# A change to a kernel

A Trainium2 kernel in Tile for eight cores. Each change is traced through the code before it is run; then its result is given, and at the end why.

## The inputs

From the reference program:

~~~python
D_MODEL = 1024
BATCH = 1
SEQ = 256
DEPTH = 2
CTX_LEN = 256
GRID_W = 64
ATTN_WIDTH = D_MODEL // 2
RWKV_WIDTH = D_MODEL - ATTN_WIDTH
ATTN_QK_DIM = 64
ATTN_V_DIM = 2 * ATTN_QK_DIM
ATTN_HEADS = ATTN_WIDTH // ATTN_V_DIM
ROPE_THETA = 10000.0
Q_BLOCK = 128
SUBLN_EPS = 1e-5
RWKV_HEAD = 64
RWKV_HEADS = RWKV_WIDTH // RWKV_HEAD
DECAY_LORA = 32
AAA_LORA = 32
MV_LORA = 32
GATE_LORA = 96
LNX_EPS = 64e-5
IN_SIZES = (ATTN_WIDTH, ATTN_WIDTH, ATTN_WIDTH,
            RWKV_WIDTH, RWKV_WIDTH, RWKV_WIDTH,
            2 * DECAY_LORA, 2 * AAA_LORA, GATE_LORA)
N_IN = sum(IN_SIZES)
D_FF = 2816
N_EXPERTS = 8
TOP_K = 2
D_FF_EXPERT = 3584
NORM_EPS = 1e-6
kernel_name = "hybrid_diffattn_rwkv7_moe_dit"
~~~

The reference program's inputs, by name, type and shape, before any split over the cores:

~~~text
x: bfloat16 [1, 256, 1024]
c: bfloat16 [1, 1024]
ctx: bfloat16 [1, 256, 1024]
c_ctx: bfloat16 [1024]
ada_w: bfloat16 [2, 1024, 6144]
ada_b: bfloat16 [2, 6144]
norm1_g: bfloat16 [2, 1024]
norm2_g: bfloat16 [2, 1024]
w_in: bfloat16 [2, 1024, 3296]
w_out: bfloat16 [2, 1024, 1024]
diff_lambda: bfloat16 [2, 4, 64]
subln_g: bfloat16 [2, 128]
rwkv_mu: bfloat16 [2, 3, 2, 512]
rwkv_w0: bfloat16 [2, 2, 512]
rwkv_w2: bfloat16 [2, 2, 32, 512]
rwkv_a0: bfloat16 [2, 2, 512]
rwkv_a2: bfloat16 [2, 2, 32, 512]
rwkv_v0: bfloat16 [1, 512]
rwkv_v1: bfloat16 [1, 512, 32]
rwkv_v2: bfloat16 [1, 32, 512]
rwkv_g2: bfloat16 [2, 96, 512]
rwkv_k_k: bfloat16 [2, 512]
rwkv_k_a: bfloat16 [2, 512]
rwkv_r_k: bfloat16 [2, 512]
lnx_w: bfloat16 [2, 512]
lnx_b: bfloat16 [2, 512]
ffn_w1: bfloat16 [1, 1024, 2816]
ffn_w3: bfloat16 [1, 1024, 2816]
ffn_w2: bfloat16 [1, 2816, 1024]
router_w: bfloat16 [1, 1024, 8]
exp_w1: bfloat16 [1, 8, 1024, 3584]
exp_w3: bfloat16 [1, 8, 1024, 3584]
exp_w2: bfloat16 [1, 8, 3584, 1024]
final_g: bfloat16 [1024]
~~~

## The kernel

This version passes the check below. Parts that the changes do not touch are left out, as marked.

~~~python
import contextlib
import math
import ml_dtypes
import numpy as np
import concourse.bass as bass
from concourse import mybir
BF = mybir.dt.bfloat16
HF = mybir.dt.float16
F32 = mybir.dt.float32
F32R = mybir.dt.float32r
I32 = mybir.dt.int32
A = mybir.AluOpType
F = mybir.ActivationFunctionType
AX = mybir.AxisListType
GROUPS = [list(range(8))]
KAPPA = -math.exp(-0.5)
HEADS8 = ("core_a", "core_b", "hbm")
def input_shard_spec():
    s = HEADS8
    return {
        "rwkv_w0": (None, None, s),
        "rwkv_w2": (None, None, None, s),
        "rwkv_a0": (None, None, s),
        "rwkv_a2": (None, None, None, s),
        "rwkv_v0": (None, s),
        "rwkv_v2": (None, None, s),
        "rwkv_g2": (None, None, s),
        "rwkv_k_k": (None, s),
        "rwkv_k_a": (None, s),
        "rwkv_r_k": (None, s),
        "lnx_w": (None, s),
        "lnx_b": (None, s),
        "ffn_w1": (None, None, s),
        "ffn_w3": (None, None, s),
        "ffn_w2": (None, s, None),
# ... lines 36 to 39 left out
def _tables():
    p = np.arange(128)
    P, Q = np.meshgrid(p, p, indexing="ij")
    chunk = (P // 64) == (Q // 64)
    blk = (P // 16) == (Q // 16)
    lt, le, gt, ge = P < Q, P <= Q, P > Q, P >= Q
    mfull = np.stack([np.stack([lt & chunk, le & chunk]), np.stack([gt & chunk, ge & chunk])])
    m16t = np.stack([lt & blk, gt & blk])
    m16 = np.stack([gt & blk, lt & blk])
    ml = np.stack([gt & chunk & ~blk, lt & chunk & ~blk])
    ident = np.eye(128)
    rot = np.zeros((128, 128))
    for b in range(0, 128, 32):
        for j in range(16):
            rot[b + j + 16, b + j] = -1.0
# ... lines 55 to 69 stand in the diff
    ]
    bft = np.concatenate([c.astype(np.float32) for c in cols], axis=1)
    inv = 10000.0 ** (-np.arange(0, 32, 2, dtype=np.float32) / 32)
    t = np.arange(256)
    row, col = (t // 64).astype(np.float32), (t % 64).astype(np.float32)
# ... lines 75 to 82 stand in the diff
    def __init__(self, tc, ins, outs):
        self.tc, self.nc, self.ins, self.out = tc, tc.nc, ins, outs[0]
        self.n = 0
        self.stack = contextlib.ExitStack()
    def T(self, pool, shape, dt, tag, bufs=None):
        self.n += 1
        key = (getattr(pool, "name", id(pool)), tag)
        kw = {} if bufs is None else {"bufs": bufs}
        return pool.tile(list(shape), dt, name=f"{tag}_{self.n}", tag=tag, **kw)
    def PS(self, tag, shape=(128, 512), dt=F32, bufs=None):
        bufs = {"n0": 3, "n1": 3}.get(tag, bufs)
        return self.T(self.psum, shape, dt, tag, bufs)
    def exchange(self, out, in_, sems=1, **kw):
        tc = self.tc
        with tc.collective(replica_groups=GROUPS, shared_outs=[out], sems=1) as cc:
            (s,) = cc.sems
            inc = cc.remote_dma_broadcast_einops(out, in_, remote_sem=s, **kw)
            cc.wait_inc(s, inc, acquire=[out])
    def gather(self, out, in_):
        self.exchange(out, in_, repeat="R p f -> S p R f")
    def a2a(self, out, in_):
        self.exchange(out, in_, rearrange="R P S F -> S P R F")
    def newton(self, pool, src, rows, n, scale, eps, floor=None):
# ... lines 106 to 111 left out
        if floor is None:
            v.tensor_scalar(out=X, in0=src, scalar1=scale, scalar2=eps, op0=A.mult, op1=A.add)
        else:
            v.tensor_scalar(out=X, in0=src, scalar1=scale, scalar2=floor, op0=A.mult, op1=A.max)
# ... lines 116 to 122 left out
    def rsqrt_bcast(self, pool, stat_mms, ntok, ncol, scale, eps, floor=None, tag="n0"):
        nc = self.nc
        st = self.PS(tag)
        for j in range(ncol):
            pairs = stat_mms(j)
            for i, (l, r) in enumerate(pairs):
                nc.tensor.matmul(st[:ntok, j : j + 1], lhsT=l, rhs=r, start=i == 0, stop=i == len(pairs) - 1)
        y = self.newton(pool, st[:ntok, 0:ncol], ntok, ncol, scale, eps, floor)
        dg = self.T(pool, [128, ncol, ntok], F32R, f"dg{ncol}_{ntok}", 1)
        for j in range(ncol):
            nc.vector.tensor_scalar(out=dg[:ntok, j, :], in0=self.idf[:ntok, 0:ntok], scalar1=y[:ntok, j : j + 1], scalar2=None, op0=A.mult)
        b = self.PS(tag)
        nc.tensor.matmul(b[:, 0 : ncol * ntok], lhsT=self.onesr[:ntok, :], rhs=dg[:ntok].rearrange("p a b -> p (a b)"), start=True, stop=True)
        return b
    def run(self):
        tc = self.tc
        with tc.sbuf_pool(name="per", bufs=1) as per:
            self.per = per
            with tc.psum_pool(name="ps", bufs=2) as psum:
                self.psum = psum
                with tc.sbuf_pool(name="ffn", bufs=1) as self.ffnp:
                    with tc.sbuf_pool(name="l0", bufs=1) as self.wp:
                        adap = tc.sbuf_pool(name="adap", bufs=1, side="right")
                        self.adap = adap.__enter__()
                        with tc.sbuf_pool(name="emb", bufs=1) as self.emb:
                            self.setup()
                        def between():
                            self.setup2()
                            adap.__exit__(None, None, None)
                            self.wl1 = self.enter(tc.sbuf_pool(name="wl1", bufs=1, side="right"))
                            self.load_layer1()
                        with tc.sbuf_pool(name="m0", bufs=1) as pool:
                            rcv, na = self.mixer(0, pool, between)
                            self.wout(0, pool, rcv, na)
                    self.ewp = self.enter(tc.sbuf_pool(name="ewp", bufs=1, side="right"))
                    self.expert_prefetch()
                    self.layer0()
                self.layer1()
            self.moe()
            self.combine()
# ... lines 163 to 170 stand in the diff
        pid = nc.sync.partition_id()
# ... lines 172 to 258 stand in the diff
        mu = ph[:, 0:12].rearrange("p (j a) -> p j a", a=2)
        v.tensor_tensor(out=der[:, 0:6], in0=mu[:, :, 0], in1=mu[:, :, 1], op=A.add)
        v.tensor_scalar(out=der[:, 0:6], in0=der[:, 0:6], scalar1=-1.0, scalar2=1.0, op0=A.mult, op1=A.add)
        v.tensor_scalar(out=der[:, 6:10], in0=pc[:, 58:62], scalar1=0.5, scalar2=None, op0=A.mult)
        v.tensor_scalar(out=der[:, 10:12], in0=ph[:, 14:16], scalar1=0.5, scalar2=None, op0=A.mult)
        v.tensor_scalar(out=der[:, 12:14], in0=ph[:, 14:16], scalar1=-0.5, scalar2=1.0, op0=A.mult, op1=A.add)
        v.tensor_scalar(out=der[:, 14:15], in0=ph[:, 18:19], scalar1=0.5, scalar2=None, op0=A.mult)
        li = [0.8 - 0.6 * math.exp(-0.3 * l) for l in range(2)]
        for l in range(2):
            v.tensor_scalar(out=der[:, 16 + l : 17 + l], in0=pc[:, 56 + l : 57 + l], scalar1=1.0 - li[l], scalar2=None, op0=A.mult)
# ... lines 269 to 278 stand in the diff
        nlam = T(per, [128, 2], F32, "nlam")
        lsv = ls[:].rearrange("p (l a) -> p l a", a=2)
        v.tensor_tensor(out=nlam[:], in0=lsv[:, :, 1], in1=lsv[:, :, 0], op=A.subtract)
# ... lines 282 to 321 stand in the diff
        mv = pc[:, 62:70].rearrange("p (a q) -> p a q", a=2)
        dv = T(self.adap, [128, 4, 96], HF, "dv")
        c0v = T(self.adap, [128, 4], F32, "c0v")
        v.tensor_tensor(out=c0v[:], in0=mv[:, 0, :], in1=mv[:, 1, :], op=A.add)
        v.tensor_scalar(out=c0v[:], in0=c0v[:], scalar1=-1.0, scalar2=1.0, op0=A.mult, op1=A.add)
        for j, co in enumerate((c0v[:], mv[:, 0, :], mv[:, 1, :])):
            nc.gpsimd.tensor_tensor(out=dv[:, :, 32 * j : 32 * j + 32], in0=v1[:], in1=co.unsqueeze(2).to_broadcast([128, 4, 32]), op=A.mult)
        wvt = T(self.adap, [128, 4, 128], BF, "wvt")
        tp = self.PS("pj", (128, 512), BF)
        for q in range(4):
            nc.tensor.transpose(tp[:, q * 128 : q * 128 + 128], wvr[:, q * 128 : q * 128 + 128], self.idb)
        nc.scalar.copy(out=wvt[:].rearrange("p q n -> p (q n)"), in_=tp[:])
        ep = self.PS("pj")
        for q in range(4):
            nc.tensor.matmul(ep[:, 0:96], lhsT=wvt[:, q, :], rhs=dv[:, q, :], start=q == 0, stop=q == 3)
        nc.scalar.copy(out=pay2[:, 20:68].bitcast(HF), in_=ep[:, 0:96])
        self.gather(rc2[:], pay2[:])
        for j in range(4):
            v.tensor_tensor(
                out=M[:, 0, 2:6].rearrange("p t k s -> p (t k) s").rearrange("p (r j) s -> p r j s", j=4)[:, :, j, :],
                in0=rc2[:, :, 2 * j : 2 * j + 2],
                in1=ab[:, 16:48].rearrange("p (r j) -> p r j", j=4)[:, :, j].unsqueeze(2).to_broadcast([128, 8, 2]),
                op=A.add,
            )
        for j in range(6):
            v.tensor_tensor(
                out=M[:, 1].rearrange("p t k s -> p (t k) s").rearrange("p (r j) s -> p r j s", j=6)[:, :, j, :],
                in0=rc2[:, :, 8 + 2 * j : 10 + 2 * j],
                in1=ab[:, 48:96].rearrange("p (r j) -> p r j", j=6)[:, :, j].unsqueeze(2).to_broadcast([128, 8, 2]),
                op=A.add,
            )
        em = T(self.per, [128, 8, 96], HF, "em")
        nc.gpsimd.tensor_copy(out=em[:], in_=rc2[:, :, 20:68].bitcast(HF))
        self.em = em
        self.coef(0, 1)
# ... lines 357 to 363 stand in the diff
    def expert_prefetch(self):
        self.ew = [self.ins[f"exp_w{i}"][0, 0] for i in (1, 3, 2)]
        self.ew1 = []
        self.msnd = self.T(self.ewp, [128, 8, 8, 32], BF, "msnd")
        for f in range(5):
            w = self.T(self.ewp, [128, 8, 512], BF, f"ew1_{f}")
            self.load(w[:], self.ew[0].rearrange("(k p) n -> p k n", p=128)[:, :, f * 512 : f * 512 + 512])
            self.ew1.append(w)
    def coef(self, l, which):
        nc = self.nc
        M, g = self.M, (self.g1, self.g2)[which]
        a = self.T(self.per, [128, 8, 2], F32, f"coef{l}{which}")
        nc.vector.tensor_scalar(out=a[:], in0=M[:, l, 3 * which + 1], scalar1=1.0, scalar2=None, op0=A.add)
        nc.vector.tensor_tensor(out=a[:], in0=a[:], in1=g[:, 8 * l : 8 * l + 8].unsqueeze(2).to_broadcast([128, 8, 2]), op=A.mult)
        self.AB[l, which] = (a, M[:, l, 3 * which])
    def modmm(self, sc, ada, t0, nt, dst):
        nc = self.nc
        ps = self.PS("pj")
        for j in range(nt):
            for k in range(8):
# ... lines 384 to 427 stand in the diff
        junk = T(self.emb, [128, 1024], BF, "junk", 2)
        for i in range(4):
            nc.scalar.activation(out=junk[:], in_=xall[:, i, :], func=F.Square, accum_out=ss[:, i : i + 1])
        rs = self.newton(self.emb, ss[:], 128, 4, 1.0 / 1024, 1e-6)
        xnT = T(self.emb, [128, 8, 512], HF, "xnT")
        for i in range(4):
            xn = T(self.emb, [128, 1024], HF, "xn", 2)
            nc.vector.tensor_scalar(out=xn[:], in0=xall[:, i, :], scalar1=rs[:, i : i + 1], scalar2=None, op0=A.mult)
            tp = self.PS(f"n{i % 2}", (128, 8, 128), HF)
            for k in range(8):
                nc.tensor.transpose(tp[:, k, :], xn[:, k * 128 : k * 128 + 128], self.idh)
            if i % 2:
                nc.vector.tensor_copy(out=xnT[:, :, i * 128 : i * 128 + 128], in_=tp[:])
            else:
# ... lines 442 to 450 stand in the diff
        tp = self.PS("n0", (128, 8, 64), BF)
        for k in range(8):
# ... lines 453 to 458 stand in the diff
        w = self.win[l]
        wt = (lambda k: w[:, k, c0 : c0 + m]) if c0 >= 0 else (lambda k: self.em[:, k, :])
        if halves:
            for s in range(2):
                for k in range(8):
                    nc.tensor.matmul(ps[64 * s : 64 * s + m, 0:256], lhsT=wt(k), rhs=self.h(k, s), start=k == 0, stop=k == 7)
        else:
            for k in range(8):
                nc.tensor.matmul(ps[:m, lo:512], lhsT=wt(k), rhs=self.hall(k) if lo == 0 else self.h(k, 1), start=k == 0, stop=k == 7)
        return ps
    def attn_proj(self, l, st):
        nc, wk, T = self.nc, self.wk, self.T
        v = nc.vector
        ps = self.proj(l, 0, 128)
        if l == 0:
            nc.scalar.copy(out=st["qT"][:, 0:256], in_=ps[0:64, 0:256])
        nc.scalar.copy(out=st["kT"][:, 0:256], in_=ps[64:128, 0:256])
        qk = T(wk, [128, 256], HF, "qk")
        nc.scalar.copy(out=qk[:], in_=ps[:, 256:512])
        rp = self.PS("pj")
        nc.tensor.matmul(rp[:, 0:256], lhsT=self.rotm, rhs=qk[:], start=True, stop=True)
        t1 = T(wk, [128, 256], F32, "rt1")
        t2 = T(wk, [128, 256], F32, "rt2")
        v.tensor_tensor(out=t1[:], in0=ps[:, 256:512], in1=self.cos, op=A.mult)
        v.tensor_tensor(out=t2[:], in0=rp[:, 0:256], in1=self.sin, op=A.mult)
        nc.gpsimd.tensor_tensor(out=st["qT"][:, 256:512], in0=t1[0:64], in1=t2[0:64], op=A.add)
        nc.gpsimd.tensor_tensor(out=st["kT"][:, 256:512], in0=t1[64:128], in1=t2[64:128], op=A.add)
# ... lines 486 to 488 left out
        nc.scalar.copy(out=vT[:], in_=vp[:])
        yield
        tp = self.PS("pj", (128, 512), HF)
        for i in range(4):
            nc.tensor.transpose(tp[:, i * 128 : i * 128 + 128], vT[:, i * 128 : i * 128 + 128], self.idh)
        nc.scalar.copy(out=st["V"][:], in_=tp[:])
        yield
    def attn(self, l, st, s, snd):
        nc, wk, T = self.nc, self.wk, self.T
# ... lines 498 to 500 left out
        for i in range(2):
            qi = 2 * s + i
            sp = self.PS("pj")
            nc.tensor.matmul(sp[:, 0 : nk * 128], lhsT=st["qT"][:, qi * 128 : qi * 128 + 128], rhs=st["kT"][:, 0 : nk * 128], start=True, stop=True)
            mx = T(wk, [128, 1], F32, "amx", 2)
            v.tensor_reduce(out=mx[:], in_=sp[:, 0 : nk * 128], axis=AX.X, op=A.max)
# ... lines 507 to 509 left out
            nc.scalar.activation(out=pr[:, 0 : nk * 128], in_=sp[:, 0 : nk * 128], func=F.Exp, scale=0.125, bias=mx[:], accum_out=sm[:])
            v.reciprocal(out=sm[:], in_=sm[:])
            dg = T(wk, [128, 128], HF, "adg", 2)
            v.tensor_scalar(out=dg[:], in0=self.idf, scalar1=sm[:], scalar2=None, op0=A.mult)
            yield
            tp = self.PS("pj")
# ... lines 516 to 518 left out
            nc.scalar.copy(out=pt[:, 0 : nk * 128], in_=tp[:, 0 : nk * 128])
            yield
            op = self.PS("pj")
            for j in range(nk):
                nc.tensor.matmul(op[:, 0:128], lhsT=st["V"][:, j, :], rhs=pt[:, j * 128 : j * 128 + 128], start=j == 0, stop=j == nk - 1)
            nc.scalar.copy(out=snd[:, 4 * i : 4 * i + 4, off : off + 32], in_=op[:, 0:128].rearrange("p (r t) -> p r t", t=32))
            yield
    def mix(self, ps, rows, l, j, dst, lo=0, hi=512):
        nc, ph, der = self.nc, self.ph, self.der
        c = 6 * l + 2 * j
        nc.scalar.activation(out=dst[:, lo:hi], in_=ps[:rows, lo:hi], func=F.Copy, scale=der[:rows, 3 * l + j : 3 * l + j + 1])
        d3 = dst[:, lo:hi].rearrange("p (s t) -> p s t", t=256)
        p3 = ps[:rows, lo:hi].rearrange("p (s t) -> p s t", t=256)
        nc.vector.scalar_tensor_tensor(out=d3[:, :, 1:256], in0=p3[:, :, 0:255], scalar=ph[:rows, c : c + 1], in1=d3[:, :, 1:256], op0=A.mult, op1=A.add)
        nc.vector.scalar_tensor_tensor(out=d3[:, :, 0:255], in0=p3[:, :, 1:256], scalar=ph[:rows, c + 1 : c + 2], in1=d3[:, :, 0:255], op0=A.mult, op1=A.add)
    def rwkv_prep(self, l, R):
        nc, wk, T = self.nc, self.wk, self.T
        v, ph, der = nc.vector, self.ph, self.der
# ... lines 537 to 539 left out
        def W(tag, dt=F32, rows=128, n=512):
            return T(wk, [rows, n], dt, tag, 1)
        psl = self.proj(l, 448, 128)
        lo = W("lo", HF)
        nc.scalar.activation(out=lo[0:64, :], in_=psl[0:64, :], func=F.Tanh)
        v.tensor_copy(out=lo[64:128, :], in_=psl[64:128, :])
        psk = self.proj(l, 256, 128)
        lp = [self.PS("n0"), self.PS("n1")]
        for j in range(2):
            nc.tensor.matmul(lp[j][:], lhsT=self.lora[l][:, 128 * j : 128 * j + 128], rhs=lo[:], start=True, stop=True)
        sg, tha = W("sg"), W("tha")
        nc.scalar.activation(out=sg[:], in_=lp[0][:], func=F.Tanh, scale=0.5, bias=der[:, 6 + l : 7 + l])
        k = W("k")
        self.mix(psk, 128, l, 1, k)
        nc.scalar.activation(out=tha[:], in_=lp[1][:], func=F.Tanh, scale=0.5, bias=der[:, 8 + l : 9 + l])
        v.tensor_scalar(out=sg[:], in0=sg[:], scalar1=0.5, scalar2=0.5, op0=A.mult, op1=A.add)
        E = W("E")
        v.tensor_tensor_scan(out=E[0:64, :], data0=self.smask[0:64, :], data1=sg[0:64, :], initial=0.0, op0=A.mult, op1=A.add)
        v.tensor_tensor_scan(out=E[64:128, ::-1], data0=self.smask[64:128, ::-1], data1=sg[64:128, ::-1], initial=0.0, op0=A.mult, op1=A.add)
        sq = W("sq", BF)
        nc.scalar.activation(out=sq[:], in_=k[:], func=F.Square, scale=ph[:, 12 + l : 13 + l])
        g.tensor_tensor(out=sg[:], in0=E[:], in1=sg[:], op=A.subtract)
        sB = self.rsqrt_bcast(wk, lambda j: [(sq[:, j * 128 : j * 128 + 128], self.onesb[:, 0:1])], 128, 4, 0.5, None, floor=1e-24)
        e1, e2, e3 = W("e1"), W("e2"), W("e3")
        nc.scalar.activation(out=e3[:], in_=E[:], func=F.Exp, scale=-KAPPA)
        nc.scalar.activation(out=e2[:], in_=E[:], func=F.Exp, scale=KAPPA)
        nc.scalar.activation(out=e1[:], in_=sg[:], func=F.Exp, scale=KAPPA)
# ... lines 567 to 570 left out
        pcb = PC[:].unsqueeze(2).to_broadcast([128, 8, 64])
        dPC = T(wk, [128, 8, 64], F32, "dPC")
        kd, kk = W("kd"), W("kk")
        fa = W("fa")
# ... lines 575 to 577 left out
        bT, kT = W("bT", F32R), W("kT_", F32R)
        bh, kh, ah = W("bh", HF), W("kh", HF), W("ah", HF)
        v.tensor_tensor(out=kT[:], in0=kd[:], in1=e3[:], op=A.mult)
        g.tensor_tensor(out=c64(kh[:]), in0=c64(kT[:]), in1=pcb, op=A.mult)
        v.scalar_tensor_tensor(out=kk[:], in0=k[:], scalar=ph[:, 12 + l : 13 + l], in1=sB[:], op0=A.mult, op1=A.mult)
# ... lines 583 to 585 left out
        nc.scalar.copy(out=q4(ah[:]), in_=AR[:, :, 0, :])
# ... lines 587 to 591 left out
        vv = W("vv", F32, 128, 256)
        self.mix(psv, 128, l, 2, vv, 0, 256)
        if l == 0:
            g.tensor_copy(out=self.vfirst[:], in_=vv[:])
        else:
            pvm = self.proj(l, -1, 96)
            vm = W("vm", HF, 96)
# ... lines 599 to 601 left out
            nc.scalar.copy(out=m3[0:32], in_=p3[0:32])
            nc.scalar.copy(out=m3[32:64, :, 1:256], in_=p3[32:64, :, 0:255])
            nc.scalar.copy(out=m3[64:96, :, 0:255], in_=p3[64:96, :, 1:256])
            vg = self.PS("pj")
            for s in range(2):
                nc.tensor.matmul(vg[64 * s : 64 * s + 64, 0:256], lhsT=self.v2[:], rhs=vm[:, 256 * s : 256 * s + 256], start=True, stop=True)
            sv, dvv = W("sv", F32, 128, 256), W("dvv", F32, 128, 256)
            nc.scalar.activation(out=sv[:], in_=vg[:, 0:256], func=F.Tanh, scale=0.5, bias=der[:, 14:15])
            g.tensor_tensor(out=dvv[:], in0=self.vfirst[:], in1=vv[:], op=A.subtract)
# ... lines 611 to 613 left out
        nc.scalar.copy(out=vb[:], in_=vv[:])
# ... lines 615 to 625 left out
        V = T(wk, [128, 2, 2, 64], HF, "Vt")
# ... lines 627 to 629 left out
        nc.scalar.copy(out=V[:].rearrange("p i s k -> p (i s k)"), in_=tp[:])
# ... lines 631 to 636 left out
    def rwkv_seg(self, l, s, need_y, R):
        nc, wk, T = self.nc, self.wk, self.T
        v = nc.vector
        mm = nc.tensor.matmul
        V, AR = R["V"], R["AR"]
# ... lines 642 to 658 left out
        rb = T(wk, [128, 2, 2, 128], HF, "rb", 2) if need_y else None
# ... lines 660 to 684 left out
        nc.scalar.copy(out=Rt[:, :, :, 0, :].rearrange("p d i k -> p i d k"), in_=tp[:, :, 0:128].rearrange("p i (d k) -> p i d k", d=2))
        nc.scalar.copy(out=BK[:].rearrange("p i b k -> p i (b k)"), in_=tp[:, :, 128:384])
# ... lines 687 to 692 left out
        nc.scalar.copy(out=Rt[:, :, :, 1, :], in_=av[:, 0:256].rearrange("p (d i k) -> p d i k", d=2, i=2))
# ... lines 694 to 724 left out
        M = T(wk, [128, 4, 128], HF, "Mm", 2)
        nc.scalar.copy(out=cat(M), in_=ps[:])
# ... lines 727 to 740 left out
        nc.scalar.copy(out=cat(R2), in_=step(R1, R1)[:])
# ... lines 742 to 746 left out
        WU = T(wk, [128, 2, 2, 2, 64], HF, "WU", 2)
        pw = ps[:].rearrange("p (d i a k) -> p d i a k", d=2, i=2, a=2)
        nc.scalar.copy(out=WU[:, 0].rearrange("p i d k -> p d i k"), in_=pw[:, :, :, 0, :])
# ... lines 750 to 785 left out
        for st in range(4 * s, 4 * s + 4 - last):
# ... lines 787 to 794 left out
        nc.scalar.copy(out=Sc[0:64, b, :], in_=S[0:64, b, :])
        nc.vector.tensor_copy(out=Sc[64:128, b, :], in_=S[64:128, b, :][:, ::-1, :])
    def rwkv_out(self, l, R, snd, off):
        nc, wk, T = self.nc, self.wk, self.T
# ... lines 799 to 804 left out
        V = R["V"]
        for s in segs:
            WU, ak, rb = R["seg", s]
# ... lines 808 to 821 left out
        nc.scalar.copy(out=rk[:], in_=gp[:, 256 : 256 + n])
        ga = T(wk, [128, n, 64], F32, "yga")
        nc.scalar.copy(out=ga[:].rearrange("p q k -> p (q k)"), in_=gp[:, 0 : 64 * n])
# ... lines 825 to 851 left out
        nc.scalar.copy(out=snd[:, :, off : off + 32], in_=tp[:].rearrange("p (r t) -> p r t", t=32))
    def mixer(self, l, pool, between=None):
        nc, T = self.nc, self.T
# ... lines 855 to 858 left out
        st = dict(qT=T(pool, [64, 512], HF, "qT"), kT=T(pool, [64, 512], HF, "kT"), V=T(pool, [128, 4, 128], HF, "Vat"))
        R = {}
# ... lines 861 to 881 left out
    def wout(self, l, pool, rcv, na):
        nc, T = self.nc, self.T
# ... lines 884 to 896 left out
        rb = self.rsqrt_bcast(pool, lambda j: [(sqf[:, j * 128 : j * 128 + 128], self.onesb[:, 0:1])], 128, nb, 1.0 / 128, 1e-5)
# ... lines 898 to 919 left out
    def norm(self, pool, na, a, b, out, tag="n0"):
        nc, T = self.nc, self.T
# ... lines 922 to 926 left out
        rb = self.rsqrt_bcast(pool, lambda j: [(sq[:, k, :], self.onesb[:, 0:1]) for k in range(8)], na, 1, 1.0 / 1024, 1e-6, tag=tag)
# ... lines 928 to 933 left out
    def layer0(self):
        nc, tc, T = self.nc, self.tc, self.T
        with tc.sbuf_pool(name="f0", bufs=1) as pool:
# ... lines 937 to 940 left out
            f1, f3, f2 = self.ffn
            g = T(pool, [128, 3, 512], HF, "fg")
            for f in range(3):
                m = 128 if f < 2 else 96
                pa, pb = self.PS("n0"), self.PS("n1")
# ... lines 946 to 948 left out
                th = T(pool, [128, 512], F32, "fth", 2)
# ... lines 950 to 966 left out
        T = self.T
# ... lines 968 to 978 left out
    def moe(self):
        tc, nc, T = self.tc, self.nc, self.T
        with tc.sbuf_pool(name="moe", bufs=1) as mp, tc.psum_pool(name="mps", bufs=1) as psum:
# ... lines 982 to 1023 left out
            cb = T(mp, [128, 2], F32, "cmb")
# ... lines 1025 to 1040 left out
        nc, T, tc, snd = self.nc, self.T, self.tc, self.snd
# ... lines 1042 to 1061 left out
    def expert_load(self, f):
        T, mp = self.T, self.mp
        a1, a3, a2 = self.ew
# ... lines 1065 to 1074 left out
    def experts(self, ps_, htm, PM, PW, snd):
        nc, T, mp = self.nc, self.T, self.mp
# ... lines 1077 to 1083 left out
        nc.scalar.copy(out=PT[:], in_=tp[:])
# ... lines 1085 to 1092 left out
        for f in range(7):
# ... lines 1094 to 1097 left out
            pa, pb = self.PS("g", bufs=4), self.PS("g", bufs=4)
# ... lines 1099 to 1101 left out
            th = T(mp, [128, 512], F32, "eth", 2)
# ... lines 1103 to 1115 left out
        nc.scalar.copy(out=ys[:, 0:512], in_=y[0][:])
        v.tensor_copy(out=ys[:, 512:1024], in_=y[1][:])
        for k in range(8):
            op = self.PS("g", bufs=4)
            mm(op[:, 0:256], lhsT=ys[:, k * 128 : k * 128 + 128], rhs=PT[:], start=True, stop=True)
            src = op[:, 0:256].rearrange("p (r t) -> p r t", r=8)
# ... lines 1122 to 1125 left out
~~~

## The check

Each version is built for the chip and then run in the instruction-level simulator with its race detector on. The run must end, and the outputs must be finite and agree with the reference within bounds. A version can fail by a data race, a semaphore race, a deadlock, NaN or inf, wrong values, a read of memory that it has not written, or a refusal by the build. The simulator fills memory that was never written with NaN and refuses most reads of bytes that still belong to an earlier tile. Tile gives a tile its slot at its first write; tiles of one tag take their slots in the order in which the code first writes them, while other ready work may be reordered; a deadlock over slots is found when the kernel is built. The race detector takes semaphore waits and drains, with what follows from them, as order. Queue order serves between TensorE's matmuls and transposes, except in the row-tile case below; on another engine it does not order a compute instruction's write after an earlier compute instruction's read, whatever the distance. It also counts as data races, when nothing orders them, two engines on one PSUM bank and 32-partition quadrant, reads included; two matmuls from different row tiles of one tiling mode into one bank and quadrant; and two Pool instructions in which different Q7 cores both read or both write the same 16 partitions, the cores being counted from each operand's start partition. A wait on an engine's compute instruction covers its earlier compute instructions. Most reads of SBUF or PSUM bytes last written under another tensor's name are refused, padding included.

## Change 1, to the kernel above

~~~diff
--- before.py
+++ after.py
@@ -55,15 +55,11 @@
             rot[b + j, b + j + 16] = 1.0
     tri = (P < Q).astype(float)
     iota = np.broadcast_to(np.arange(256), (128, 256))
-    smask = np.ones((128, 512))
-    smask[:64, 0::64] = 0.0
-    smask[64:, 63::64] = 0.0
     cols = [
         mfull.transpose(2, 0, 1, 3).reshape(128, 512),
         m16t.transpose(1, 0, 2).reshape(128, 256),
         m16.transpose(1, 0, 2).reshape(128, 256),
         ml.transpose(1, 0, 2).reshape(128, 256),
-        ident,
         rot,
         tri,
         iota,
@@ -75,8 +71,8 @@
     dims = np.arange(64)
     ang = np.where((dims < 32)[:, None], row[None, :], col[None, :]) * inv[dims % 16][:, None]
     cos, sin = np.cos(ang), np.sin(ang)
-    f32t = np.concatenate([np.tile(cos, (2, 1)), np.tile(sin, (2, 1)), smask, ident, ident[:, :64] + ident[:, 64:]], axis=1)
-    return bft.astype(ml_dtypes.bfloat16), f32t.astype(np.float32)
+    f32t = np.concatenate([np.tile(cos, (2, 1)), np.tile(sin, (2, 1))], axis=1)
+    return bft.astype(ml_dtypes.bfloat16), f32t.astype(np.float32), ident.astype(ml_dtypes.bfloat16)
 def kernel(tc, ins, outs):
     Kernel(tc, ins, outs).run()
 class Kernel:
@@ -163,8 +159,14 @@
             self.stack.close()
     def enter(self, cm):
         return self.stack.enter_context(cm)
-    def load(self, out, in_):
-        self.nc.sync.dma_start(out=out, in_=in_)
+    def load(self, out, in_, after=None):
+        i = self.nc.sync.dma_start(out=out, in_=in_)
+        if after is not None:
+            self.after(i, after)
+        return i
+    def after(self, later, earlier):
+        info = mybir.DependencyInfo(mybir.DependencyClass.Sync, mybir.DependencyReason.DATA)
+        self.tc.add_manual_dep(later.ins, earlier.ins.name, info, reason="paced load")
     def setup(self):
         nc, ins, per, wp = self.nc, self.ins, self.per, self.wp
         T = self.T
@@ -172,87 +174,131 @@
         self.pid = pid
         half = nc.sync.snap(pid // 2)
         self.half = half
-        ra = T(per, [70, 128], BF, "ra")
-        self.load(ra[0:8, :], ins["c"][0].rearrange("(k p) -> k p", p=128))
-        self.load(ra[8:16, :], ins["c_ctx"].rearrange("(k p) -> k p", p=128))
+        g, sd = nc.gpsimd.dma_start, nc.scalar.dma_start
+        bft, f32t, ident = _tables()
+        bfd, f32d, idd = (nc.inline_tensor(x, name=n) for x, n in ((bft, "bft"), (f32t, "f32t"), (ident, "idt")))
+        idt = T(per, [128, 128], BF, "idt")
+        self.idb = idt[:]
+        raA = T(self.emb, [32, 128], BF, "raA")
+        raB = T(self.emb, [38, 128], BF, "raB")
+        rab = T(self.emb, [96, 128], BF, "rab")
+        rb = T(self.emb, [19, 64], BF, "rb")
+        self.load(raA[0:8, :], ins["c"][0].rearrange("(k p) -> k p", p=128))
+        self.load(raA[8:16, :], ins["c_ctx"].rearrange("(k p) -> k p", p=128))
+        self.load(idt[:], idd[:])
+        sd(out=raA[16:32, :], in_=ins["norm1_g"].rearrange("l (k p) -> (l k) p", p=128))
+        sd(out=rab[:], in_=ins["ada_b"].rearrange("l (j p) -> (l j) p", p=128))
+        ada = T(self.adap, [128, 8, 1536], BF, "ada")
+        aw = [ins["ada_w"][l].rearrange("(k p) n -> p k n", p=128) for l in range(2)]
+        self.load(ada[:, :, 0:256], aw[0][:, :, bass.ds(pid * 256, 256)])
         xall = T(self.emb, [128, 4, 1024], BF, "xall")
         self.load(xall[:, 0:2, :], ins["ctx"][0].rearrange("(a p) d -> p a d", p=128))
         self.load(xall[:, 2:4, :], ins["x"][0].rearrange("(a p) d -> p a d", p=128))
-        ada = T(self.adap, [128, 8, 1536], BF, "ada")
-        aw = [ins["ada_w"][l].rearrange("(k p) n -> p k n", p=128) for l in range(2)]
-        self.load(ada[:, :, 0:256], aw[0][:, :, bass.ds(pid * 256, 256)])
-        bft, f32t = _tables()
-        bfd, f32d = nc.inline_tensor(bft, name="bft"), nc.inline_tensor(f32t, name="f32t")
+        sd(out=rb[12:14, :], in_=ins["rwkv_k_k"][:, :])
+        sd(out=rb[14:16, :], in_=ins["rwkv_k_a"][:, :])
+        sd(out=rb[16:18, :], in_=ins["rwkv_r_k"][:, :])
+        sd(out=rb[18:19, :], in_=ins["rwkv_v0"][:, :])
+        self.load(rb[0:12, :], ins["rwkv_mu"].rearrange("l j a n -> (l j a) n")[:, bass.ds(pid * 64, 64)])
+        g(out=raB[26:28, :], in_=ins["rwkv_w0"].rearrange("l d n -> l (d n)"))
+        g(out=raB[28:30, :], in_=ins["rwkv_a0"].rearrange("l d n -> l (d n)"))
+        g(out=raB[0:16, :], in_=ins["norm2_g"].rearrange("l (k p) -> (l k) p", p=128))
+        g(out=raB[16:24, :], in_=ins["final_g"].rearrange("(k p) -> k p", p=128))
+        g(out=raB[24:26, :], in_=ins["subln_g"][:, :])
+        g(out=raB[30:38, :], in_=ins["rwkv_mu"][1, 2].rearrange("a (q p) -> (a q) p", p=128))
+        v = nc.vector
+        onesb = T(per, [128, 128], BF, "onesb")
+        onesr = T(per, [128, 128], F32R, "onesr")
+        idf = T(per, [128, 128], F32, "idf")
+        idh = T(per, [128, 128], HF, "idh")
+        id2 = T(per, [128, 64], F32, "id2")
+        smask = T(per, [128, 512], BF, "smask")
+        v.memset(onesb[:], 1.0)
+        v.tensor_copy(out=onesr[:], in_=onesb[:])
+        v.memset(smask[:], 1.0)
+        v.memset(smask[0:64, 0::64], 0.0)
+        v.memset(smask[64:128, 63::64], 0.0)
+        v.tensor_copy(out=idh[:], in_=idt[:])
+        v.tensor_copy(out=idf[:], in_=idt[:])
+        for d in range(2):
+            v.tensor_copy(out=id2[64 * d : 64 * d + 64, :], in_=idt[64 * d : 64 * d + 64, 64 * d : 64 * d + 64])
+        self.onesr, self.onesb, self.idf, self.idh, self.id2, self.smask = onesr, onesb, idf[:], idh, id2[:], smask
+        pc = T(per, [128, 166], F32, "pc")
+        pa = self.PS("n0", (128, 32), BF)
+        nc.tensor.transpose(pa[:], raA[:], self.idb[0:32, 0:32])
+        v.tensor_copy(out=pc[:, 0:32], in_=pa[:])
+        self.pc = pc
+        self.g1, self.g2, self.gf = pc[:, 16:32], pc[:, 32:48], pc[:, 48:56]
+        sc = T(per, [128, 8, 4], BF, "sc")
+        cc = T(per, [128, 2, 8], F32, "cc")
+        th = T(per, [128, 2, 8], F32, "cth")
+        nc.scalar.activation(out=th[:], in_=pc[:, 0:16].rearrange("p (s k) -> p s k", s=2), func=F.Tanh, scale=0.5)
+        v.tensor_scalar(out=th[:], in0=th[:], scalar1=0.5, scalar2=0.5, op0=A.mult, op1=A.add)
+        for s in range(2):
+            v.tensor_tensor(out=cc[:, s, :], in0=th[:, 1 - s, :], in1=pc[:, 8 - 8 * s : 16 - 8 * s], op=A.mult)
+        ccv = cc[:].rearrange("p s k -> p k s")
+        v.tensor_copy(out=sc[:, :, 0:2], in_=ccv)
+        v.tensor_tensor(out=sc[:, :, 2:4], in0=ccv, in1=sc[:, :, 0:2], op=A.subtract)
+        M = T(per, [128, 2, 6, 8, 2], F32, "M")
+        self.M = M
+        pay1 = T(per, [128, 4], F32, "pay1")
+        rc1 = T(per, [128, 8, 4], F32, "rc1")
+        pay = self.modmm(sc, ada, 0, 2, pay1[:])
+        self.gather(rc1[:], pay1[:])
+        pa = self.PS("n1", (128, 96), BF)
+        nc.tensor.transpose(pa[:], rab[:], self.idb[0:96, 0:96])
+        v.tensor_copy(out=pc[:, 70:166], in_=pa[:])
+        ab = pc[:, 70:166]
+        put = v.tensor_tensor(
+            out=M[:, 0, 0:2].rearrange("p t k s -> p (t k) s"),
+            in0=rc1[:].rearrange("p r (j s) -> p (r j) s", s=2),
+            in1=ab[:, 0:16].unsqueeze(2).to_broadcast([128, 16, 2]),
+            op=A.add,
+        )
+        self.AB = {}
+        self.coef(0, 0)
+        w0, rest = self.load_win(wp, 0, pay, put)
+        xown = T(self.emb, [64, 1024], BF, "xown")
         cb = T(per, [128, bft.shape[1]], BF, "cb")
+        self.load(cb[:], bfd[:], put)
+        self.load_head_small(0)
+        first = self.embed(xall, xown)
+        rest()
         cf = T(per, [128, f32t.shape[1]], F32, "cf")
-        self.load(cb[:], bfd[:])
-        self.load(cf[:], f32d[:])
-        g = nc.gpsimd.dma_start
-        g(out=ra[16:32, :], in_=ins["norm1_g"].rearrange("l (k p) -> (l k) p", p=128))
-        g(out=ra[32:48, :], in_=ins["norm2_g"].rearrange("l (k p) -> (l k) p", p=128))
-        g(out=ra[48:56, :], in_=ins["final_g"].rearrange("(k p) -> k p", p=128))
-        g(out=ra[56:58, :], in_=ins["subln_g"][:, :])
-        g(out=ra[58:60, :], in_=ins["rwkv_w0"].rearrange("l d n -> l (d n)"))
-        g(out=ra[60:62, :], in_=ins["rwkv_a0"].rearrange("l d n -> l (d n)"))
-        g(out=ra[62:70, :], in_=ins["rwkv_mu"][1, 2].rearrange("a (q p) -> (a q) p", p=128))
-        rab = T(per, [96, 128], BF, "rab")
-        g(out=rab[:], in_=ins["ada_b"].rearrange("l (j p) -> (l j) p", p=128))
-        rb = T(per, [19, 64], BF, "rb")
-        self.load(rb[0:12, :], ins["rwkv_mu"].rearrange("l j a n -> (l j a) n")[:, bass.ds(pid * 64, 64)])
-        g(out=rb[12:14, :], in_=ins["rwkv_k_k"][:, :])
-        g(out=rb[14:16, :], in_=ins["rwkv_k_a"][:, :])
-        g(out=rb[16:18, :], in_=ins["rwkv_r_k"][:, :])
-        g(out=rb[18:19, :], in_=ins["rwkv_v0"][:, :])
-        w0 = self.load_win(wp, 0)
-        xown = T(self.emb, [64, 1024], BF, "xown")
-        self.load(xown[0:32, :], ins["ctx"][0][bass.ds(pid * 32, 32), :])
-        self.load(xown[32:64, :], ins["x"][0][bass.ds(pid * 32, 32), :])
-        self.load_head_small()
-        self.load(ada[:, :, 256:768], aw[0][:, :, bass.ds(pid * 512 + 2048, 512)])
+        self.load(cf[:], f32d[:], first)
+        self.load(xown[0:32, :], ins["ctx"][0][bass.ds(pid * 32, 32), :], first)
+        self.load(xown[32:64, :], ins["x"][0][bass.ds(pid * 32, 32), :], first)
+        self.mfull = cb[:, 0:512]
+        self.m16t, self.m16, self.ml = cb[:, 512:768], cb[:, 768:1024], cb[:, 1024:1280]
+        self.rotm, self.trim, self.iota = cb[:, 1280:1408], cb[:, 1408:1536], cb[:, 1536:1792]
+        self.cos, self.sin = cf[:, 0:256], cf[:, 256:512]
+        self.load(ada[:, :, 256:768], aw[0][:, :, bass.ds(pid * 512 + 2048, 512)], first)
+        self.load(ada[:, :, 768:1536], aw[1][:, :, bass.ds(pid * 768, 768)], first)
+        wvr = T(self.adap, [128, 512], BF, "wvr")
+        self.load(wvr[:], ins["w_in"][1][bass.ds(pid * 128, 128), 2560:3072], first)
+        v1 = T(self.adap, [128, 4, 32], BF, "v1")
+        self.load(v1[:], ins["rwkv_v1"][0].rearrange("(q p) n -> p q n", p=128), first)
         wo0 = T(wp, [128, 8, 1024], BF, "wo0")
-        self.load(wo0[:], ins["w_out"][0].rearrange("(k p) n -> p k n", p=128))
+        self.load(wo0[:], ins["w_out"][0].rearrange("(k p) n -> p k n", p=128), first)
         f1 = T(self.ffnp, [128, 8, 352], BF, "f1")
         f3 = T(self.ffnp, [128, 8, 352], BF, "f3")
         f2 = T(self.ffnp, [128, 3, 1024], BF, "f2")
-        self.load(f1[:], ins["ffn_w1"][0].rearrange("(k p) n -> p k n", p=128))
-        self.load(f3[:], ins["ffn_w3"][0].rearrange("(k p) n -> p k n", p=128))
-        self.load(f2[:, 0:2, :], ins["ffn_w2"][0][0:256, :].rearrange("(k p) n -> p k n", p=128))
-        self.load(f2[0:96, 2, :], ins["ffn_w2"][0][256:352, :])
-        self.load(ada[:, :, 768:1536], aw[1][:, :, bass.ds(pid * 768, 768)])
-        wvr = T(self.adap, [128, 512], BF, "wvr")
-        self.load(wvr[:], ins["w_in"][1][bass.ds(pid * 128, 128), 2560:3072])
-        v1 = T(self.adap, [128, 4, 32], BF, "v1")
-        self.load(v1[:], ins["rwkv_v1"][0].rearrange("(q p) n -> p q n", p=128))
+        self.load(f1[:], ins["ffn_w1"][0].rearrange("(k p) n -> p k n", p=128), first)
+        self.load(f3[:], ins["ffn_w3"][0].rearrange("(k p) n -> p k n", p=128), first)
+        self.load(f2[:, 0:2, :], ins["ffn_w2"][0][0:256, :].rearrange("(k p) n -> p k n", p=128), first)
+        self.load(f2[0:96, 2, :], ins["ffn_w2"][0][256:352, :], first)
         self.rwt = T(per, [128, 8, 9], BF, "rwt")
-        self.load(self.rwt[:, :, 0:8], ins["router_w"][0].rearrange("(k p) n -> p k n", p=128))
-        self.load(self.rwt[:, :, 8:9], ins["router_w"][0].rearrange("(k p) n -> p k n", p=128)[:, :, bass.ds(pid, 1)])
+        self.load(self.rwt[:, :, 0:8], ins["router_w"][0].rearrange("(k p) n -> p k n", p=128), first)
+        self.load(self.rwt[:, :, 8:9], ins["router_w"][0].rearrange("(k p) n -> p k n", p=128)[:, :, bass.ds(pid, 1)], first)
         self.win, self.wo, self.ffn = [w0], [wo0], (f1, f3, f2)
-        self.mfull = cb[:, 0:512]
-        self.m16t, self.m16, self.ml = cb[:, 512:768], cb[:, 768:1024], cb[:, 1024:1280]
-        self.idb, self.rotm, self.trim, self.iota = cb[:, 1280:1408], cb[:, 1408:1536], cb[:, 1536:1664], cb[:, 1664:1920]
-        self.cos, self.sin, self.smask, self.idf, self.id2 = cf[:, 0:256], cf[:, 256:512], cf[:, 512:1024], cf[:, 1024:1152], cf[:, 1152:1216]
-        onesr = T(per, [128, 128], F32R, "onesr")
-        idr = T(per, [128, 128], F32R, "idr")
-        onesb = T(per, [128, 128], BF, "onesb")
-        nc.vector.memset(onesb[:], 1.0)
-        nc.vector.tensor_copy(out=onesr[:], in_=onesb[:])
-        nc.vector.tensor_copy(out=idr[:], in_=self.idf)
-        idh = T(per, [128, 128], HF, "idh")
-        nc.vector.tensor_copy(out=idh[:], in_=self.idf)
-        self.idh = idh
-        self.onesr, self.onesb, self.idr = onesr, onesb, idr
-        pa = self.PS("n0", (128, 256), BF)
-        nc.tensor.transpose(pa[:, 0:70], ra[0:70, :], self.idb[0:70, 0:70])
-        nc.tensor.transpose(pa[:, 70:166], rab[0:96, :], self.idb[0:96, 0:96])
+        pa = self.PS("n0", (128, 38), BF)
+        nc.tensor.transpose(pa[:], raB[:], self.idb[0:38, 0:38])
         pb = self.PS("n1", (64, 64), BF)
         nc.tensor.transpose(pb[:, 0:19], rb[0:19, :], self.idb[0:19, 0:19])
-        pc = T(per, [128, 166], F32, "pc")
-        nc.vector.tensor_copy(out=pc[:], in_=pa[:, 0:166])
+        v.tensor_copy(out=pc[:, 32:70], in_=pa[:])
         ph = T(per, [128, 19], F32, "ph")
-        nc.vector.tensor_copy(out=ph[0:64, :], in_=pb[:, 0:19])
-        nc.vector.tensor_copy(out=ph[64:128, :], in_=pb[:, 0:19])
-        self.pc, self.ph = pc, ph
-        self.g1, self.g2, self.gf = pc[:, 16:32], pc[:, 32:48], pc[:, 48:56]
+        nc.scalar.copy(out=ph[0:64, :], in_=pb[:, 0:19])
+        nc.scalar.copy(out=ph[64:128, :], in_=pb[:, 0:19])
+        self.ph = ph
         der = T(per, [128, 32], F32, "der")
         self.der = der
         v = nc.vector
@@ -269,10 +315,16 @@
         rkb = T(per, [128, 2], BF, "rkb")
         v.tensor_copy(out=rkb[:], in_=ph[:, 16:18])
         self.rkb = rkb
+        self.sc, self.ada, self.wvr, self.v1, self.put_ab = sc, ada, wvr, v1, ab
+    def setup2(self):
+        nc, ins, per, wp, T = self.nc, self.ins, self.per, self.wp, self.T
+        v = nc.vector
+        sc, ada, wvr, v1, ab, pc, M = self.sc, self.ada, self.wvr, self.v1, self.put_ab, self.pc, self.M
         dl = T(self.adap, [128, 2, 2, 2, 64], BF, "dl")
+        li = [0.8 - 0.6 * math.exp(-0.3 * l) for l in range(2)]
         nc.gpsimd.dma_start(out=dl[:].rearrange("p l a b n -> p (l a b n)"), in_=ins["diff_lambda"].rearrange("l a n -> (l a n)").unsqueeze(0).to_broadcast([128, 512]))
         dm = T(self.adap, [128, 2, 2, 64], F32, "dm")
-        v.tensor_tensor(out=dm[:].rearrange("p l a n -> p (l a) n"), in0=dl[:, :, :, 0, :].rearrange("p l a n -> p (l a) n"), in1=dl[:, :, :, 1, :].rearrange("p l a n -> p (l a) n"), op=A.mult)
+        nc.gpsimd.tensor_tensor(out=dm[:].rearrange("p l a n -> p (l a) n"), in0=dl[:, :, :, 0, :].rearrange("p l a n -> p (l a) n"), in1=dl[:, :, :, 1, :].rearrange("p l a n -> p (l a) n"), op=A.mult)
         ls = T(self.adap, [128, 4], F32, "ls")
         v.tensor_reduce(out=ls[:], in_=dm[:].rearrange("p l a n -> p (l a) n"), axis=AX.X, op=A.add)
         nc.scalar.activation(out=ls[:], in_=ls[:], func=F.Exp)
@@ -282,40 +334,7 @@
         for l in range(2):
             v.tensor_scalar(out=nlam[:, l : l + 1], in0=nlam[:, l : l + 1], scalar1=-li[l], scalar2=None, op0=A.add)
         self.nlam = nlam
-        sc = T(per, [128, 8, 4], BF, "sc")
-        cc = T(per, [128, 2, 8], F32, "cc")
-        th = T(per, [128, 2, 8], F32, "cth")
-        nc.scalar.activation(out=th[:, 0, :], in_=pc[:, 8:16], func=F.Tanh, scale=0.5)
-        nc.scalar.activation(out=th[:, 1, :], in_=pc[:, 0:8], func=F.Tanh, scale=0.5)
-        v.tensor_scalar(out=th[:], in0=th[:], scalar1=0.5, scalar2=0.5, op0=A.mult, op1=A.add)
-        v.tensor_tensor(out=cc[:, 0, :], in0=th[:, 0, :], in1=pc[:, 8:16], op=A.mult)
-        v.tensor_tensor(out=cc[:, 1, :], in0=th[:, 1, :], in1=pc[:, 0:8], op=A.mult)
-        for s in range(2):
-            v.tensor_copy(out=sc[:, :, s], in_=cc[:, s, :])
-            v.tensor_tensor(out=sc[:, :, 2 + s], in0=cc[:, s, :], in1=sc[:, :, s], op=A.subtract)
-        M = T(per, [128, 2, 6, 8, 2], F32, "M")
-        self.M = M
-        pay1 = T(per, [128, 4], F32, "pay1")
-        rc1 = T(per, [128, 8, 4], F32, "rc1")
-        self.modmm(sc, ada, 0, 2, pay1[:])
-        self.gather(rc1[:], pay1[:])
-        ab = pc[:, 70:166]
-        def put(dst, src, bias, n):
-            v.tensor_tensor(
-                out=dst.rearrange("p t k s -> p (t k) s"),
-                in0=src,
-                in1=bias.unsqueeze(2).to_broadcast([128, n, 2]),
-                op=A.add,
-            )
-        put(M[:, 0, 0:2], rc1[:].rearrange("p r (j s) -> p (r j) s", s=2), ab[:, 0:16], 16)
-        self.AB = {}
-        self.coef(0, 0)
-        self.embed(xall, xown)
-        self.sc, self.ada, self.wvr, self.v1, self.put_ab = sc, ada, wvr, v1, ab
-    def setup2(self):
-        nc, ins, per, wp, T = self.nc, self.ins, self.per, self.wp, self.T
-        v = nc.vector
-        sc, ada, wvr, v1, ab, pc, M = self.sc, self.ada, self.wvr, self.v1, self.put_ab, self.pc, self.M
+        self.load_head_small(1)
         pay2 = T(per, [128, 68], F32, "pay2")
         rc2 = T(self.adap, [128, 8, 68], F32, "rc2")
         self.modmm(sc, ada, 2, 10, pay2[:, 0:20])
@@ -357,7 +376,9 @@
         self.coef(1, 0)
         self.coef(1, 1)
     def load_layer1(self):
-        self.win.append(self.load_win(self.wl1, 1))
+        w, rest = self.load_win(self.wl1, 1)
+        rest()
+        self.win.append(w)
         wo1 = self.T(self.wl1, [128, 8, 1024], BF, "wo1")
         self.load(wo1[:], self.ins["w_out"][1].rearrange("(k p) n -> p k n", p=128))
         self.wo.append(wo1)
@@ -384,44 +405,47 @@
                 nc.tensor.matmul(ps[:, 4 * j : 4 * j + 4], lhsT=ada[:, k, (t0 + j) * 128 : (t0 + j + 1) * 128], rhs=sc[:, k, :], start=k == 0, stop=k == 7)
         st = self.T(self.per, [128, 12, 4], F32, "mst", 2)
         nc.vector.tensor_copy(out=st[:, 0:nt, :].rearrange("p t c -> p (t c)"), in_=ps[:, 0 : 4 * nt])
-        nc.vector.tensor_tensor(out=dst.rearrange("p (t s) -> p t s", s=2), in0=st[:, 0:nt, 0:2], in1=st[:, 0:nt, 2:4], op=A.add)
-    def load_win(self, pool, l):
+        return nc.vector.tensor_tensor(out=dst.rearrange("p (t s) -> p t s", s=2), in0=st[:, 0:nt, 0:2], in1=st[:, 0:nt, 2:4], op=A.add)
+    def load_win(self, pool, l, a1=None, a2=None):
         W = self.ins["w_in"][l].rearrange("(k p) n -> p k n", p=128)
         pid, half = self.pid, self.half
         w = self.T(pool, [128, 8, 800], BF, f"win{l}")
         G = W[:, :, 0:3072].rearrange("p k (g n) -> p k g n", n=512)
-        for dst, g in ((0, 0), (64, 1), (128, 3), (256, 4), (384, 5)):
-            self.load(w[:, :, dst : dst + 64], G[:, :, g, bass.ds(pid * 64, 64)])
-        self.load(w[:, :, 448:672], W[:, :, 3072:3296])
-        self.load(w[:, :, 672:800], W[:, :, bass.ds(half * 128 + 1024, 128)])
-        self.nc.gpsimd.tensor_copy(out=w[:, :, 192:256], in_=w[:, :, 128:192])
-        self.nc.gpsimd.tensor_copy(out=w[:, :, 320:384], in_=w[:, :, 256:320])
-        return w
-    def load_head_small(self):
+        self.load(w[:, :, 448:672], W[:, :, 3072:3296], a1)
+        for dst, g in ((256, 4), (384, 5), (128, 3), (0, 0), (64, 1)):
+            self.load(w[:, :, dst : dst + 64], G[:, :, g, bass.ds(pid * 64, 64)], a1 if g == 4 else a2)
+        self.load(w[:, :, 672:800], W[:, :, bass.ds(half * 128 + 1024, 128)], a2)
+        def rest():
+            self.nc.vector.tensor_copy(out=w[:, :, 320:384], in_=w[:, :, 256:320])
+            self.nc.vector.tensor_copy(out=w[:, :, 192:256], in_=w[:, :, 128:192])
+        return w, rest
+    def load_head_small(self, l):
         nc, ins, per, T = self.nc, self.ins, self.per, self.T
         g = nc.gpsimd.dma_start
-        self.lora, self.gw, self.lnx = [], [], []
-        for l in range(2):
-            t = T(per, [128, 256], BF, f"lora{l}")
-            nc.gpsimd.memset(t[:], 0.0)
-            for d in range(2):
-                g(out=t[32 * d : 32 * d + 32, 64 * d : 64 * d + 64], in_=ins["rwkv_w2"][l, d])
-                g(out=t[64 + 32 * d : 96 + 32 * d, 128 + 64 * d : 192 + 64 * d], in_=ins["rwkv_a2"][l, d])
-            self.lora.append(t)
-            t = T(per, [96, 64], BF, f"gw{l}")
-            g(out=t[:], in_=ins["rwkv_g2"][l])
-            self.gw.append(t)
-            t = T(per, [128, 2, 64], BF, f"lnx{l}")
-            g(out=t[:, 0, :], in_=ins["lnx_w"][l].unsqueeze(0).to_broadcast([128, 64]))
-            g(out=t[:, 1, :], in_=ins["lnx_b"][l].unsqueeze(0).to_broadcast([128, 64]))
-            self.lnx.append(t)
+        if l == 0:
+            self.lora, self.gw, self.lnx = [], [], []
+        t = T(per, [128, 256], BF, f"lora{l}")
+        nc.gpsimd.memset(t[:], 0.0)
+        for d in range(2):
+            g(out=t[32 * d : 32 * d + 32, 64 * d : 64 * d + 64], in_=ins["rwkv_w2"][l, d])
+            g(out=t[64 + 32 * d : 96 + 32 * d, 128 + 64 * d : 192 + 64 * d], in_=ins["rwkv_a2"][l, d])
+        self.lora.append(t)
+        t = T(per, [96, 64], BF, f"gw{l}")
+        g(out=t[:], in_=ins["rwkv_g2"][l])
+        self.gw.append(t)
+        t = T(per, [128, 2, 64], BF, f"lnx{l}")
+        g(out=t[:, 0, :], in_=ins["lnx_w"][l].unsqueeze(0).to_broadcast([128, 64]))
+        g(out=t[:, 1, :], in_=ins["lnx_b"][l].unsqueeze(0).to_broadcast([128, 64]))
+        self.lnx.append(t)
+        if l == 0:
+            self.BD = T(per, [128, 8, 128], HF, "BDb")
+            nc.gpsimd.memset(self.BD[:], 0.0)
+            self.vfirst = T(per, [128, 256], F32, "vfirst")
+            return
         v2 = T(per, [96, 64], BF, "v2")
         for j in range(3):
             g(out=v2[32 * j : 32 * j + 32, :], in_=ins["rwkv_v2"][0])
         self.v2 = v2
-        self.BD = T(per, [128, 8, 128], HF, "BDb")
-        nc.gpsimd.memset(self.BD[:], 0.0)
-        self.vfirst = T(per, [128, 256], F32, "vfirst")
     def embed(self, xall, xown):
         nc, wp, T = self.nc, self.wp, self.T
         ss = T(self.emb, [128, 4], F32, "ss")
@@ -442,9 +466,16 @@
                 nc.scalar.copy(out=xnT[:, :, i * 128 : i * 128 + 128], in_=tp[:])
         hT = T(wp, [128, 8, 2, 256], HF, "hT")
         a, b = self.AB[0, 0]
-        for s in range(2):
-            for k in range(8):
-                nc.vector.tensor_scalar(out=hT[:, k, s, :], in0=xnT[:, k, s * 256 : s * 256 + 256], scalar1=a[:, k, s : s + 1], scalar2=b[:, k, s : s + 1], op0=A.mult, op1=A.add)
+        first = None
+        for k in range(8):
+            for s in range(2):
+                o, i = hT[:, k, s, :], xnT[:, k, s * 256 : s * 256 + 256]
+                a_, b_ = a[:, k, s : s + 1], b[:, k, s : s + 1]
+                if (2 * k + s) % 3 == 1:
+                    nc.scalar.activation(out=o, in_=i, func=F.Identity, scale=a_, bias=b_)
+                else:
+                    x = nc.vector.tensor_scalar(out=o, in0=i, scalar1=a_, scalar2=b_, op0=A.mult, op1=A.add)
+                    first = first or x
         self.h = lambda k, s: hT[:, k, s, :]
         self.hall = lambda k: hT[:, k].rearrange("p s t -> p (s t)")
         X = T(self.per, [128, 8, 64], F32, "X")
@@ -453,6 +484,7 @@
             nc.tensor.transpose(tp[:, k, :], xown[:, k * 128 : k * 128 + 128], self.idb[0:64, 0:64])
         nc.scalar.copy(out=X[:], in_=tp[:])
         self.X = X
+        return first
     def proj(self, l, c0, m, lo=0, halves=False, tag="pj"):
         nc = self.nc
         ps = self.PS(tag)
~~~

### Trace

1. The diff in order.
- `_tables`: `smask`, `ident` and the folded identity leave the tables; `ident` becomes a third return value.
- `load` and `after`: an optional manual Sync dependency from a load onto an earlier instruction.
- `setup`: `ra` [70,128] in `per` becomes `raA` [32,128] and `raB` [38,128] in `emb`; `rab` and `rb` move to `emb`; `idt` is loaded, and constants `idf`, `idh`, `id2`, `smask` are built on chip; `idr` disappears; the modulation matmuls and the gather move before `load_win`; most loads are paced by `put` or `first`; `self.embed(xall, xown)` moves up.
- `setup2`: `dm` moves to Pool; `load_head_small(1)` is added.
- `load_win`: a new load order, and a `rest()` closure for the two copies, now on VectorE.
- `load_head_small`: split by layer.
- `embed`: the 16 scale-and-add operations are divided between ScalarE and VectorE, and `first` is returned.

2. Tables. The column order of `cb` without `ident` is 512+256+256+256 = 1280, then rot 128 to 1408, tri to 1536, iota to 1792. The new slices `cb[:, 1280:1408]`, `1408:1536` and `1536:1792` agree. `cf` is cos 0:256 and sin 256:512, as sliced.

3. On-chip constants. `smask` is set to 1, then to 0 at `[0:64, 0::64]` and `[64:128, 63::64]`, which are the old table's places. `id2` takes `idt[0:64, 0:64]` and `idt[64:128, 64:128]`, both 64x64 identities, equal to `ident[:, :64] + ident[:, 64:]`. Each is written before its readers in code order. `smask` in bf16 as `data0` holds only 0 and 1, so the narrower dtype loses nothing.

4. Is any row of the small loads lost? `raA` holds c at 0:8, c_ctx at 8:16, norm1 at 16:32: all 32 rows. `raB` holds norm2 at 0:16, final at 16:24, subln at 24:26, w0 at 26:28, a0 at 28:30, mu at 30:38: all 38 rows. Transposed into `pc[:, 32:70]`, these land at the old columns (58:62 for w0 and a0, 62:70 for mu). `rab` fills `pc[:, 70:166]`. `rb` has rows 0:12, 12:14, 14:16, 16:18, 18:19, all 19 filled. Nothing is missing.

5. Does the first modulation see its inputs? `th[:, 0]` is now from c (`pc[:, 0:8]`) and `th[:, 1]` from c_ctx. For s=0 the product is `th[:, 1] * pc[:, 8:16]`; for s=1 it is `th[:, 0] * pc[:, 0:8]`. Both match the old `cc`. `coef(0, 0)` reads `M[:, 0, 0:2]`, written by `put`, and `g1` columns 16:24, written by the `raA` copy. `put` reads `pc[:, 70:86]`, filled just above it. The order is right.

6. The pacing edges. `self.after(i, after)` names an instruction traced earlier: `pay` from `modmm`, which now returns its last VectorE add, `put`, or `first`. In `embed`, k=0, s=0 gives (0)%3 = 0, so the VectorE branch sets `first`; k=0, s=1 gives 1, the ScalarE branch; k=7, s=1 gives 15%3 = 0, VectorE. `first` is therefore never None. ScalarE's `scale * in + bias` with [128,1] operands is the same function, and the operands are in SBUF. Does an edge point backwards? `first` depends on `xnT` and on `AB[0, 0]`, which need `xall`, `idh`, `put`; none of these waits on `first`. For these loads no cycle appears.

7. The layer 0 weights. `load_win(wp, 0, pay, put)` writes columns 0:192, 256:320, 384:448, 448:672, 672:800; `rest()` fills 192:256 and 320:384 from loaded bytes. `rest()` runs in `setup`, before the mixer's projections. Every column is covered.

8. The moved call, `xown`. The lines in order are `xown = T(self.emb, [64, 1024], BF, "xown")`, then the `cb` load, then `self.load_head_small(0)`, then `first = self.embed(xall, xown)`, then `rest()`, the `cf` load, and only then `self.load(xown[0:32, :], ..., first)` and `self.load(xown[32:64, :], ..., first)`. Does `embed` still read `xown`? The last hunk's context keeps, inside `embed`, `nc.tensor.transpose(tp[:, k, :], xown[:, k * 128 : k * 128 + 128], self.idb[0:64, 0:64])` for k in 0..7, ahead of `nc.scalar.copy(out=X[:], in_=tp[:])` and the new `return first`. So at k=0 the transpose reads `xown[:, 0:128]`, at k=3 `[:, 384:512]`, at k=7 `[:, 896:1024]`, and no instruction traced before has written one byte of that tile.

9. Could dependency tracking turn the order round? Dependencies come from the tile's access history as traced. When the transposes are traced that history is empty, so they get no read-after-write edge; the later loads get a write-after-read edge behind the transposes. The manual edge to `first` also points only from load to `first`. Nothing makes a transpose wait for the loads; the edges demand the opposite. `xown` also gets its slot only at its first write, so at the transposes it has none. The data read is either never-written memory or another tile's; the builder may object at the same read. The suspicion ends in a failure.

10. Remaining places. `dm` on Pool reads and writes SBUF only, which is legal. `load_head_small(1)` appends `lora1`, `gw1`, `lnx1` and `v2` in `setup2`, before layer 1. `self.idr` has lost its definition; whether left-out lines use it cannot be told. Space: `per` loses `ra`, `rab`, `rb`, `idr` and shrinks `cb` and `cf` by more than the new constants take; `emb` grows by under 1 KiB.

11. Weighing. The tables, pacing edges, weights and modulation hold. The eight transposes of `xown` in `embed` precede both of its loads on every schedule, since the edges run from read to write. That is a read of a tile never written. The forecast is that this read is refused first; a smaller possibility is that its missing slot surfaces as a builder refusal or a slot deadlock, or that it surfaces as NaN in `X`.

Verdict before the run: it reads memory that it has not written, or goes out of bounds (chance of passing: 3 in 100).

### Result

The version produced NaN or inf.

~~~text
concourse.bass_interp.WorkerFailure: Worker process crashed during simulation: 1 (exit code 1), 2 (exit code 1), 3 (exit code 1), 4 (exit code 1), 5 (exit code 1), 6 (exit code 1), 7 (exit code 1), 8 (exit code 1)
Worker 1 raised bass_rust.NonfiniteError: n0_50_313 has 65536 nan elements, 100%
(The other workers' errors are in this exception's `raised`, and on stderr.)
~~~

## Trying a fix

Step 8 found this fault. `n0_50_313` has 65536 elements, 128 x 8 x 64, the shape of the "n0" tile that `embed` fills by transposing `xown`; all are NaN, since both loads of `xown` are traced after `embed`. They must precede it, so they are paced by `put`, as `first` comes from `embed`.

~~~diff
--- before.py
+++ after.py
@@ -262,10 +262,10 @@
         self.load(cb[:], bfd[:], put)
         self.load_head_small(0)
+        self.load(xown[0:32, :], ins["ctx"][0][bass.ds(pid * 32, 32), :], put)
+        self.load(xown[32:64, :], ins["x"][0][bass.ds(pid * 32, 32), :], put)
         first = self.embed(xall, xown)
         rest()
         cf = T(per, [128, f32t.shape[1]], F32, "cf")
         self.load(cf[:], f32d[:], first)
-        self.load(xown[0:32, :], ins["ctx"][0][bass.ds(pid * 32, 32), :], first)
-        self.load(xown[32:64, :], ins["x"][0][bass.ds(pid * 32, 32), :], first)
         self.mfull = cb[:, 0:512]
         self.m16t, self.m16, self.ml = cb[:, 512:768], cb[:, 768:1024], cb[:, 1024:1280]
~~~

The two loads fill all 64 rows and 1024 columns of `xown` before the eight transposes are traced, so each transpose waits for them. `put` does not depend on `xown`, so its edge closes no cycle, and no tile is added. The build already passed, which clears the removed `idr`. What remains is a second fault behind the NaN, such as a race around the on-chip constants or the split of `embed`; none is seen in the printed lines. Chance of passing: 83 in 100.

The patched version passed the check.

The pass confirms the order and that the build needs no `idr`; the patched version was not run on a chip. The patch cures the fault: the eight transposes now wait for both loads. It gives up only the pacing of these two loads on `first`. "They must precede it" is too strong: `first` could have stayed, had the transposes and the copy into `X` been moved out of `embed`, below the loads.

## Why change 1 failed

Tile derives dependencies from the order of the code, and the stated rule that unwritten memory holds NaN gives the report. Before the change both loads of `xown` stood in `setup` above `self.embed(xall, xown)`, which protected the transposes.

The kernel would be wrong on a chip too, though it was not run there: `X` would be built from whatever bytes stood there and not from the `ctx` and `x` rows.

The trace in hindsight. The forecast was right about the cause: step 8 decided it, and step 9 confirmed that no edge reverses the order. It surfaced as NaN in the transposes' own PSUM tile.

Step 11 is false in "this read is refused first": the read ran and returned NaN, so the verdict named the wrong kind of failure. Its lesser option named NaN in `X`, one copy later than the message.

Step 9's remark on the slot, "at the transposes it has none", follows from the stated rule on slots, but the builder's objection that it allowed for did not come: the build did finish. Step 10 left `idr` open; the patched version also lacks it and passes, which settles that doubt. No second fault showed.

To carry over. When a change moves a call earlier or delays loads onto an instruction that the call returns, check every buffer the callee reads against the loads and other writes still below the call: Tile orders by the code, so a late write waits for the reader instead of feeding it.
